# A change to a kernel

A Trainium2 kernel in Tile for eight cores. Each change is traced through the code before it is run; then its result is given, and at the end why.

## The inputs

From the reference program:

~~~python
D_MODEL = 1024
BATCH = 1
SEQ = 1024
DEPTH = 1
N_BRANCH = 4
BW = 256
EPS = 1e-6
RWKV_HEADS = 4
RWKV_HEAD = BW // RWKV_HEADS
RWKV_DECAY_LORA = 64
RWKV_A_LORA = 64
RWKV_SHIFT_WIDTH = 3 * BW + RWKV_DECAY_LORA + RWKV_A_LORA
RWKV_LN_EPS = 64e-5
HGRN_HEADS = 4
HGRN_EXPAND = BW // HGRN_HEADS
HGRN_VHEAD = BW // HGRN_HEADS
HGRN_CHUNK = 64
RET_HEADS = 4
RET_VHEAD = BW // RET_HEADS
RET_QKHEAD = RET_VHEAD // 2
RET_QK = RET_HEADS * RET_QKHEAD
RET_CHUNK = 128
ROPE_BASE = 10000.0
LRU_BLOCKS = 4
LRU_BLOCK = BW // LRU_BLOCKS
CONV_WIDTH = 4
LRU_C = 8.0
IN_SPLITS = (
    BW, BW, BW, RWKV_DECAY_LORA, RWKV_A_LORA, BW,
    BW, BW, BW, BW,
    RET_QK, RET_QK, BW, BW,
    BW, BW,
    N_BRANCH * D_MODEL,
)
IN_WIDTH = sum(IN_SPLITS)
kernel_name = "hybrid_rwkv7_hgrn2_retnet_rglru_trunk"
~~~

The reference program's inputs, by name, type and shape, before any split over the cores:

~~~text
x: bfloat16 [1, 1024, 1024]
c: bfloat16 [1, 1024]
norm_g: bfloat16 [1, 1024]
w_mod: bfloat16 [1, 1024, 3072]
b_mod: bfloat16 [1, 3072]
w_in: bfloat16 [1, 1024, 7552]
rwkv_mu: bfloat16 [1, 896]
rwkv_w0: bfloat16 [1, 256]
rwkv_w2: bfloat16 [1, 64, 256]
rwkv_a0: bfloat16 [1, 256]
rwkv_a2: bfloat16 [1, 64, 256]
rwkv_kk: bfloat16 [1, 256]
rwkv_ka: bfloat16 [1, 256]
rwkv_rk: bfloat16 [1, 256]
rwkv_ln_g: bfloat16 [1, 256]
rwkv_ln_b: bfloat16 [1, 256]
hgrn_lb: bfloat16 [1, 256]
hgrn_norm_g: bfloat16 [1, 256]
ret_norm_g: bfloat16 [1, 256]
lru_conv_w: bfloat16 [1, 4, 256]
lru_conv_b: bfloat16 [1, 256]
lru_wa: bfloat16 [1, 4, 64, 64]
lru_ba: bfloat16 [1, 256]
lru_wx: bfloat16 [1, 4, 64, 64]
lru_bx: bfloat16 [1, 256]
lru_lam: bfloat16 [1, 256]
w_branch: bfloat16 [1, 4, 256, 1024]
w_out: bfloat16 [1, 1024, 1024]
final_g: bfloat16 [1024]
~~~

## The kernel

This version passes the check below. Parts that the changes do not touch are left out, as marked.

~~~python
import ml_dtypes
import numpy as np
import concourse.bass as bass
from concourse import mybir
from concourse.libnrt import PhysicalAddress, get_dma_mask_from_physical, logical_to_physical_core_id
BF = mybir.dt.bfloat16
F32 = mybir.dt.float32
U16 = mybir.dt.uint16
AF = mybir.ActivationFunctionType
OP = mybir.AluOpType
ds = bass.ds
HALO = 4
W = 128 + HALO
LEVELS = (64, 32, 16, 8, 4, 2, 1)
def input_shard_spec():
    return {
        "x": (None, ("core_a", "core_b", "hbm"), None),
        "w_mod": (None, None, ("core_a", "core_b", "hbm")),
        "b_mod": (None, ("core_a", "core_b", "hbm")),
    }
class _Pack:
    def __init__(self):
        self.parts, self.at, self.n = [], {}, 0
    def add(self, name, arr):
        arr = np.asarray(arr, dtype=np.float64).reshape(128, -1)
        self.at[name] = (self.n, self.n + arr.shape[1])
        self.parts.append(arr)
        self.n += arr.shape[1]
    def array(self):
        return np.concatenate(self.parts, axis=1)
def _tables():
# ... lines 32 to 37 left out
    hm = np.zeros((128, 7, 64))
    for li, m in enumerate(LEVELS):
        c = np.arange(64)
        blk = c // m
# ... lines 42 to 85 left out
def kernel(tc, ins, outs):
    nc = tc.nc
    V, A, G, T = nc.vector, nc.scalar, nc.gpsimd, nc.tensor
# ... lines 89 to 96 left out
    with ExitStack() as es:
# ... lines 98 to 100 left out
        def S(shape, dt, name, tag=None):
            return sb.tile(shape, dt, name=name, tag=tag or name)
        def P2(name):
            return ps.tile([128, 512], F32, name=name, tag="mm", bufs=2)
        def PG(name):
            return ps.tile([128, 512], F32, name=name, tag="g", bufs=6)
# ... lines 107 to 122 left out
        win = ins["w_in"][0].rearrange("(k p) n -> p k n", p=128)
        gw = S([128, 4096], BF, "gw")
        ws = []
        off0 = pid_sp + ((pid_sp + 1) // 8) * 4
        off1 = pid_sp + 9 + (pid_sp + 6) // 8 + ((pid_sp + 5) // 8) * 4 + ((pid_sp + 3) // 8) * 4
        off2 = pid_sp + 7 + ((pid_sp + 6) // 8) * 6 + ((pid_sp + 4) // 8) * 4 + ((pid_sp + 2) // 8) * 3
        offs = (off0, off1, off2)
        def load_ws(q):
            w = gw[:, 1024 * q:1024 * q + 1024].rearrange("p (k n) -> p k n", k=8)
            ws.append(w)
            return nc.sync.dma_start(w, win[:, :, ds(nc.sync.snap(offs[q] * 128), 128)])
        load_ws(0)
        PR = S([37, 128], BF, "PR")
        at = {}
        r = 0
        for key, n in (("rwkv_mu", 7), ("rwkv_w0", 2), ("rwkv_a0", 2), ("rwkv_kk", 2), ("rwkv_ka", 2), ("rwkv_rk", 2),
                       ("lru_lam", 2), ("lru_conv_w", 8), ("lru_conv_b", 2), ("lru_ba", 2), ("lru_bx", 2),
                       ("hgrn_norm_g", 2), ("ret_norm_g", 2)):
            src = ins[key][0]
            src = src.flatten().rearrange("(r c) -> r c", c=128)
            nc.sync.dma_start(PR[r:r + n, :], src)
            at[key] = r
            r += n
        lora = S([128, 256], BF, "lora")
        nc.sync.dma_start(lora[0:64, :], ins["rwkv_w2"][0])
        nc.sync.dma_start(lora[64:128, :], ins["rwkv_a2"][0])
        load_ws(1)
        load_ws(2)
        CB = S([128, cb.n], BF, "CB")
        nc.sync.dma_start(CB[:], cb_d[:])
        CU = S([128, cu.n], U16, "CU")
        nc.sync.dma_start(CU[:], cu_d[:])
        def cbs(name):
            a, b = cb.at[name]
            return CB[:, a:b]
        xg = S([128, 2, 8, 4, 128], BF, "xg", tag="gH")
        modr = S([128, 8, 3], F32, "modr")
        dst = [S([128, 8, W], BF, "dst%d" % s) for s in range(3)]
        mgd = S([128, 8, 512], BF, "mgd")
        SRx = S([128, 8, 128], F32, "SRx")
        SR = SRx[:].bitcast(BF)
        SHx = S([128, 8, 102], F32, "SHx")
        SH = SHx[:].bitcast(BF)
        big = S([128, 2, 8, 512], BF, "big")
        cc = es.enter_context(tc.collective(
            replica_groups=[list(range(8))],
            shared_outs=[xg[:], modr[:], dst[0][:], dst[1][:], dst[2][:], mgd[:], SRx[:], SHx[:], big[:]], sems=14))
        def gather(i, o, src):
            inc = cc.remote_dma_broadcast_einops(o[:], src[:], remote_sem=cc.sems[i], repeat="R p f -> S p R f")
            cc.wait_inc(cc.sems[i], 16, acquire=[o[:]])
        def a2a(i, o, src):
            cc.remote_dma_broadcast_einops(o[:], src, remote_sem=cc.sems[i], rearrange="R p S f -> S p R f")
            cc.wait_inc(cc.sems[i], 16, acquire=[o[:]])
        mh = S([128, 8], F32, "mh")
        G.memset(mh[:], -0.5)
        eps6 = S([128, 1], F32, "eps6")
        G.memset(eps6[:], 1e-6)
        eps64 = S([128, 1], F32, "eps64")
        G.memset(eps64[:], 64e-5)
        zeros = S([128, 512], BF, "zeros")
        def zero_ps(t, n):
            T.matmul(t[:, 0:n], lhsT=zeros[:, 0:128], rhs=zeros[:, 0:n], start=True, stop=True, skip_group_check=True)
        def mm(o, l, r_, start=True, stop=True):
            T.matmul(o, lhsT=l, rhs=r_, start=start, stop=stop, skip_group_check=True)
        def keep_warm(t, n, rhs=None):
            for _ in range(n):
                if rhs is None:
                    T.matmul(t[:, 0:512], lhsT=zeros[:, 0:128], rhs=zeros[:, 0:512], start=True, stop=True, skip_group_check=True)
                else:
                    T.matmul(t[:, 0:512], lhsT=ident, rhs=rhs, start=True, stop=True, skip_group_check=True)
        ALL = {mybir.EngineType.PE, mybir.EngineType.DVE, mybir.EngineType.Activation, mybir.EngineType.Pool}
        front = tc.manual_schedule(engines=ALL)
        front.__enter__()
# ... lines 196 to 199 left out
        cth = S([128, 8], F32, "cth")
        A.activation(cth[:], c_sb[:], AF.Tanh, scale=0.5)
        csl = S([128, 8], F32, "csl")
        V.scalar_tensor_tensor(csl[:], cth[:], 1.0, c_sb[:], OP.add, OP.mult)
# ... lines 204 to 206 left out
        scr = [wk.tile([128, 1024], BF, name="scr", tag="scr", bufs=2) for _ in range(2)]
# ... lines 208 to 214 left out
        V.tensor_scalar(dg[:], ident, rs[:], None, OP.mult)
        xl = gw[:, 3072:4096].rearrange("p (a k t) -> p a k t", a=2, k=4)
        modp = P2("modp")
        mods = S([128, 3], F32, "mods")
        sends = []
        def share(i, o, src):
            cc.remote_dma_broadcast_einops(o, src, remote_sem=cc.sems[i], repeat="R p k t -> S p R k t")
            sends.append(cc.last_trigger)
        tps = [PG("xtp") for _ in range(2)]
        for hf in range(2):
            for q in range(4):
                k = 4 * hf + q
                T.matmul(tps[hf][:, 128 * q:128 * q + 128], lhsT=xo[:, 128 * k:128 * k + 128], rhs=dg[:], start=True, stop=True)
        for hf in range(2):
            i_ = tps[hf][:].rearrange("p (q t) -> p q t", q=4)
            A.copy(xl[:, hf, 0:2], i_[:, 0:2])
            V.tensor_copy(xl[:, hf, 2:4], i_[:, 2:4])
        for i in range(3):
            for k in range(8):
                T.matmul(modp[:, i:i + 1], lhsT=wmod[:, k, 128 * i:128 * i + 128], rhs=sc[:, k:k + 1], start=(k == 0), stop=False, skip_group_check=True)
            T.matmul(modp[:, i:i + 1], lhsT=bm[0:1, 128 * i:128 * i + 128], rhs=one1[:], start=False, stop=True, skip_group_check=True)
        V.tensor_copy(mods[:], modp[:, 0:3])
        share(7, xg[:, 0], xl[:, 0])
        cc.remote_dma_broadcast_einops(modr[:], mods[:], remote_sem=cc.sems[0], repeat="R p f -> S p R f")
        share(8, xg[:, 1], xl[:, 1])
        last_send = sends[-1].ins
        cc.wait_inc(cc.sems[0], 16, acquire=[modr[:]])
        cc.wait_inc(cc.sems[7], 16, acquire=[xg[:, 0]])
        cc.wait_inc(cc.sems[8], 16, acquire=[xg[:, 1]])
        lw = S([128, 2, 2, 128], BF, "lw")
        G.memset(lw[:], 0.0)
        G.memset(zeros[:], 0.0)
        SC = S([128, 8, 128], BF, "SC")
# ... lines 248 to 260 left out
        LH = S([128, 2, 9], F32, "LH")
# ... lines 262 to 273 left out
        ngp = ps.tile([128, 1024], BF, name="ngp", tag="mm", bufs=2)
# ... lines 275 to 280 left out
        V.scalar_tensor_tensor(gk[:], md[:, 8:16], 1.0, ngt[:], OP.add, OP.mult)
        def hn(k):
            return xg[:, k // 4, :, k % 4, :]
        def modulate(k):
            if k % 4 == 2:
                A.activation(hn(k), hn(k), AF.Identity, bias=md[:, k:k + 1], scale=gk[:, k:k + 1])
            else:
                V.tensor_scalar(hn(k), hn(k), gk[:, k:k + 1], md[:, k:k + 1], OP.mult, OP.add)
        halves = [[(P2 if q == 0 else PG)("u%d" % q) for _ in range(2)] for q in range(3)]
        def project(q, ks):
            for k in ks:
                for hf in range(2):
                    T.matmul(halves[q][hf][:].rearrange("p (r t) -> p r t", r=4), lhsT=ws[q][:, k, :], rhs=hn(k)[:, 4 * hf:4 * hf + 4, :], start=(k == 0), stop=(k == 7), skip_group_check=True)
        def features(q):
            u = usrc[q]
            for hf in range(2):
                o = u[:, 4 * hf:4 * hf + 4, HALO:W]
                i_ = halves[q][hf][:].rearrange("p (q t) -> p q t", q=4)
                if hf == 0 or q == 2:
                    A.copy(o, i_)
                else:
                    V.tensor_copy(o, i_)
            (G if q == 2 else V).tensor_copy(u[:, 1:8, 0:HALO], u[:, 0:7, 128:W])
            a2a(1 + q, dst[q], u)
            return cc.last_trigger.ins
        def after(send, *dmas):
            for d in dmas:
                tc.add_manual_dep(d.ins, send.name, mybir.DependencyInfo(mybir.DependencyClass.Sync, mybir.DependencyReason.DATA), reason="load behind an exchange")
# ... lines 309 to 315 left out
        sent = features(0)
        wmg = big[:, 1]
        after(sent, nc.sync.dma_start(wmg, win[:, :, ds(nc.sync.snap(pid_sp * 512 + 3456), 512)]))
        prp = ps.tile([128, 1024], BF, name="prp", tag="mm", bufs=2)
        T.transpose(prp[:, 0:37], PR[:], ident[0:37, 0:37])
        PT = S([128, 37], F32, "PT")
        V.tensor_copy(PT[:], prp[:, 0:37])
        def par(key, i=0, n=1):
            return PT[:, at[key] + i:at[key] + i + n]
# ... lines 325 to 330 left out
        HP = S([128, 8], F32, "HP")
        V.tensor_scalar(HP[:, 0:4], PT[:, at["rwkv_w0"]:at["rwkv_w0"] + 4], 0.5, None, OP.mult)
        V.tensor_scalar(HP[:, 4:8], PT[:, at["lru_ba"]:at["lru_ba"] + 4], 0.5, None, OP.mult)
        KA = S([128, 4], F32, "KA")
        V.tensor_scalar(KA[:, 0:2], par("rwkv_ka", 0, 2), 0.5, None, OP.mult)
        V.tensor_scalar(KA[:, 2:4], par("rwkv_ka", 0, 2), -0.5, 1.0, OP.mult, OP.add)
        NG = S([128, 4], F32, "NG")
# ... lines 338 to 344 left out
        PC = S([128, 514], BF, "PC")
        gCs = S([128, 9], F32, "gCs")
        after(sent, nc.sync.dma_start(wl[:, :, 0:256], win[:, :, 1664:1920]),
              nc.sync.dma_start(wl[:, :, 256:512], win[:, :, 2432:2688]),
              nc.sync.dma_start(PC[:], pc_d[ds(pid_sp, 1), :, :].rearrange("o p f -> p (o f)")),
              nc.sync.dma_start(gCs[:], gc_d[ds(pid_sp, 1), :, :].rearrange("o p f -> p (o f)")))
        for gi, key in enumerate(("lru_wa", "lru_wx")):
            wv = ins[key][0].rearrange("(p h) i j -> h i p j", h=2)
            for hf in range(2):
# ... lines 354 to 359 left out
        SUM = SUMx[:].bitcast(BF)
        SUHx = S([128, 102], F32, "SUHx")
        SUH = SUHx[:].bitcast(BF)
        SUHf = SUHx[:, 96:102]
        mxa, mxb = P2("mxa"), P2("mxb")
        def shifted(o, q):
            mm(o, ident, d0[:, q, cur], start=True, stop=False)
            mm(o, mud[:, q, 0, :], d0[:, q, prev], start=False, stop=False)
            mm(o, mud[:, q, 1, :], d0[:, q, cur], start=False, stop=True)
        shifted(mxa[:, 256:384], 6)
        for p in range(2):
# ... lines 371 to 374 left out
        tw = S([128, 128], BF, "tw")
        A.activation(tw[0:64, :], mxa[0:64, 256:384], AF.Tanh)
        V.tensor_copy(tw[64:128, :], mxa[64:128, 256:384])
        ksq = S([128, 256], BF, "ksq")
        for p in range(2):
            A.activation(ksq[:, 128 * p:128 * p + 128], k_[:, p, :], AF.Square, scale=par("rwkv_kk", p))
        knp = PG("knp")
        for p in range(2):
# ... lines 383 to 395 left out
        for p in range(2):
            A.activation(th[:, 0, p, :], zps[0][:, 128 * p:128 * p + 128], AF.Tanh, bias=HP[:, p:p + 1], scale=0.5)
        for p in range(2):
            A.activation(kk0[:, p, :], k_[:, p, :], AF.Identity, scale=par("rwkv_kk", p))
        for p in range(2):
            A.activation(th[:, 1, p, :], zps[1][:, 128 * p:128 * p + 128], AF.Tanh, bias=HP[:, 2 + p:3 + p], scale=0.5)
        rv = S([128, 4, 128], BF, "rv")
        r_, v_ = rv[:, 0:2, :], rv[:, 2:4, :]
        c_dec = -0.5 * float(np.exp(-0.5))
        lwt = wk.tile([128, 256], F32, name="lwt", tag="tf", bufs=8)
# ... lines 406 to 410 left out
        E2 = S([128, 2, 128], F32, "E2")
        A.activation(E2[:], bt[:, :, 1:129], AF.Exp, scale=-1.0)
        A.copy(rv[:].rearrange("p a t -> p (a t)"), mxb[:])
        fr = [d0[:, 7, cur], d1[:, 2, cur]]
        fa = wk.tile([128, 2, 128], F32, name="fa", tag="tf", bufs=8)
        sp = S([128, 8], F32, "sp")
        khg = S([128, 2, 128], BF, "khg")
        for p in range(2):
            A.activation(fa[:, p, :], fr[p], AF.Softplus, scale=-1.0)
        A.activation(sp[:, 0:2], par("lru_lam", 0, 2), AF.Softplus, scale=-1.0)
        rnb = S([128, 4, 64], BF, "rnb")
        V.tensor_copy(rnb[:], rn[:].unsqueeze(2).to_broadcast([128, 4, 64]))
# ... lines 423 to 426 left out
        am = wk.tile([128, 2, 128], F32, name="am", tag="tf", bufs=8)
        V.tensor_scalar(am[:], th[:, 1], -0.5, -0.5, OP.mult, OP.add)
        kk = S([128, 2, 128], BF, "kk")
        V.tensor_tensor(kk[:].rearrange("p a b -> p (a b)"), kkf, rnp[:, 0:256], OP.mult)
        AR = S([128, 2, 2, 128], BF, "AR")
        V.tensor_tensor(AR[:, :, 0, :], kk[:], E3[:, :, 0:128], OP.mult)
        nka = S([128, 2, 128], BF, "nka")
        V.tensor_tensor(nka[:], kk[:], am[:], OP.mult)
        KB = S([128, 2, 2, 128], BF, "KB")
        V.tensor_tensor(KB[:, 0], nka[:], E2[:], OP.mult)
        masks = {}
        def hr(h):
            return slice(64 * (h % 2), 64 * (h % 2) + 64), h // 2
        def byhalf(t, hf):
            return t.rearrange("p (a b) t -> p a b t", b=2)[:, :, hf]
        for n in ("lt", "le", "m1", "m1t"):
            a, b = cu.at[n]
            masks[n] = CU[:, a:b].unsqueeze(1).to_broadcast([128, 2, 128])
        sab = [PG("sab") for _ in range(2)]
        for hf in range(2):
            rows = slice(64 * hf, 64 * hf + 64)
            for p in range(2):
                mm(sab[hf][:, 128 * p:128 * p + 128], KB[rows, 0, p, :], AR[rows, p, 0, :])
            for p in range(2):
                mm(sab[hf][:, 256 + 128 * p:384 + 128 * p], AR[rows, p, 0, :], KB[rows, 0, p, :])
        features_done = features(2)
        hno = S([128, 8, 128], BF, "hno", tag="gM")
        for hf in range(2):
            A.copy(hno[:, 4 * hf:4 * hf + 4, :].unsqueeze(1), xg[:, hf, ds(pid_a, 1), :, :])
        for p in range(2):
            A.activation(khg[:, p, :], fr[p], AF.Tanh, scale=-0.5)
        for w_, n, lo in ((-1, "lt", 0), (0, "m1", 256), (1, "m1t", 0)):
            for hf in range(2):
                V.copy_predicated(byhalf(SC[:, 0:4], hf) if w_ < 0 else DD0[:, :, w_, hf, :], masks[n], sab[hf][:, lo:lo + 256].rearrange("p (a t) -> p a t", a=2))
        mgs = gw[:].rearrange("p (r n) -> p r n", r=8)
        box = {}
        def gate_start(j):
            mp = box["mgp"] = P2("mgp")
            for k in range(8):
                T.matmul(mp[:], lhsT=hn(k)[:, j, :], rhs=wmg[:, k, :], start=(k == 0), stop=(k == 7))
        def gate_end(j):
            A.activation(mgs[:, j, :], box["mgp"][:], AF.Tanh, scale=0.5)
        def merge_gate(j):
            gate_start(j)
            gate_end(j)
        gate_start(0)
        front.__exit__(None, None, None)
        mid = tc.manual_schedule(engines={mybir.EngineType.DVE, mybir.EngineType.Activation, mybir.EngineType.Pool})
        mid.__enter__()
        wb = S([128, 8, 1024], BF, "wb", tag="gX")
        lng = S([128, 256], BF, "lng")
        lnb = S([128, 256], BF, "lnb")
        fg = S([128, 1024], BF, "fg")
        after(features_done, nc.sync.dma_start(lng[:], ins["rwkv_ln_g"][0].partition_broadcast(128)),
              nc.sync.dma_start(lnb[:], ins["rwkv_ln_b"][0].partition_broadcast(128)),
              nc.sync.dma_start(wb[:], ins["w_branch"][0].rearrange("b (p q) n -> q (b p) n", q=128)),
              nc.sync.dma_start(fg[:], ins["final_g"][:].partition_broadcast(128)))
        wo_d = ins["w_out"][0].rearrange("(k p) n -> p k n", p=128)
        woa = usw[:].rearrange("p (k n) -> p k n", k=4)
        after(features_done, nc.sync.dma_start(woa, wo_d[:, 0:4]))
        def off_block(m, eng):
            t = wk.tile([128, 4, 128], BF, name="offb", tag="offb", bufs=3)
            eng.tensor_tensor(t[:], SC[:, 0:4], cbs("inv%d" % m).unsqueeze(1).to_broadcast([128, 4, 128]), OP.mult)
            box[m] = t
        def evac(st, o, i_):
            if st == 0:
                A.copy(o, i_)
            else:
                V.tensor_copy(o, i_)
        def level(m, fill_a=None, fill_b=None):
            off, new = box[m], {}
            with tc.high_priority():
                banks = []
                for st in range(2):
                    Dc, Dt = box["D", st], box["Dt", st]
                    p1, x2 = PG("p1"), PG("x2")
                    for h in range(2):
                        mm(p1[:, 128 * h:128 * h + 128], off[:, 2 * st + h, :], Dc[:, h, :])
                    if st == 0:
                        mm(x2[:], ident, box["DD", st].rearrange("p w h t -> p (w h t)"), start=True, stop=True)
                    banks.append((p1, x2))
                for st in range(2):
                    Dc, Dt = box["D", st], box["Dt", st]
                    p1, x2 = banks[st]
                    P1 = wk.tile([128, 2, 128], BF, name="P1", tag="P1%d" % st, bufs=2)
                    evac(st, P1[:].rearrange("p h t -> p (h t)"), p1[:, 0:256])
                    for h in range(2):
                        if m != 64:
                            mm(x2[:, 128 * h:128 * h + 128], Dt[:, h, :], P1[:, h, :], start=st == 1, stop=True)
                    for h in range(2):
                        mm(x2[:, 256 + 128 * h:384 + 128 * h], P1[:, h, :], Dt[:, h, :], start=st == 1, stop=True)
            if m < 32:
                off_block(4 * m, G)
            if fill_a:
                fill_a()
            with tc.high_priority():
                for st in range(2):
                    new[st] = wk.tile([128, 2, 2, 128], BF, name="DD", tag="DD%d" % st, bufs=2)
# ... lines 525 to 537 left out
        def keep(st, t):
            box["DD", st], box["D", st], box["Dt", st] = t, t[:, 0], t[:, 1]
# ... lines 540 to 553 left out
        tpp = ps.tile([128, 8, 128], BF, name="tpp", tag="g", bufs=6)
# ... lines 555 to 557 left out
        VT = S([128, 256], BF, "VT")
        A.copy(VT[:], tpp[:, 0:2, :].rearrange("p a b -> p (a b)"))
        AAV = S([128, 4, 2, 64], BF, "AAV")
# ... lines 561 to 567 left out
        KE = S([128, 8, 2, 128], BF, "KE")
        yc = S([128, 2, 128], BF, "yc")
        lt = S([128, 2, 2, 128], F32, "lt")
        la = wk.tile([128, 2, 128], F32, name="la", tag="tf", bufs=8)
        ltn = wk.tile([128, 2, 128], F32, name="ltn", tag="tf", bufs=8)
        mult = wk.tile([128, 2, 128], F32, name="mult", tag="tf", bufs=8)
# ... lines 574 to 576 left out
        RS = S([128, 4, 128], BF, "RS")
        VL = S([128, 512], BF, "VL")
# ... lines 579 to 585 left out
        QT = S([128, 2, 128], BF, "QT")
        box["Kt"] = Kt
        SG = S([128, 8, 128], BF, "SG")
        gt = S([128, 8, 128], BF, "gt")
        QE = El
        def score_rb():
            t = [PG("score") for _ in range(2)]
            for hf in range(2):
                rows = slice(64 * hf, 64 * hf + 64)
                for p in range(2):
                    mm(t[hf][:, 128 * p:128 * p + 128], KB[rows, 0, p, :], AR[rows, p, 1, :])
                V.copy_predicated(byhalf(SC[:, 4:8], hf), masks["le"], t[hf][:, 0:256].rearrange("p (a t) -> p a t", a=2))
        ltle = CU[:, cu.at["lt"][0]:cu.at["le"][1]].unsqueeze(1).to_broadcast([128, 2, 256])
        def score_k(hf):
            rows = slice(64 * hf, 64 * hf + 64)
            t = box["sk"] = PG("score")
            for p in range(2):
                mm(t[:, 256 * p:256 * p + 256], KB[rows, 1, p, :], AR[rows, p, :, :].rearrange("k a t -> k (a t)"))
        def score_k_end(hf):
            V.copy_predicated(SCk[:].rearrange("p (a b) s t -> p a b (s t)", b=2)[:, :, hf], ltle, box["sk"][:].rearrange("p (a t) -> p a t", a=2))
        def level_decays():
            for li, m in enumerate(LEVELS):
                bv = b_.rearrange("p a (n w) -> p (a n) w", w=2 * m)
                dv = Dl[:, li].rearrange("p a (n w) -> p (a n) w", w=2 * m)
                ref = bv[:, :, m - 1:m].to_broadcast([128, 128 // m, m])
                G.tensor_tensor(dv[:, :, 0:m], ref, bv[:, :, 0:m], OP.subtract)
                G.tensor_tensor(dv[:, :, m:2 * m], bv[:, :, m:2 * m], ref, OP.subtract)
        def weigh_keys(a, b):
            V.tensor_tensor(KE[:, a:b], El[:, a:b], khg[:].unsqueeze(1).to_broadcast([128, b - a, 2, 128]), OP.mult)
        def weigh_queries(a, b):
            V.tensor_tensor(QE[:, a:b], El[:, a:b], qh.unsqueeze(1).to_broadcast([128, b - a, 2, 128]), OP.mult)
        iyt = wk.tile([128, 2, 128], F32, name="iyt", tag="tf", bufs=8)
        iy = wk.tile([128, 2, 128], F32, name="iy", tag="tf", bufs=8)
        def f2a():
            score_k(0)
        def f2b():
# ... lines 622 to 629 left out
            for p in range(2):
                for j in range(4):
                    T.matmul(xcp[:, 128 * p:128 * p + 128], lhsT=cwd[:, 2 * j + p, :], rhs=d1[:, 5 + p, HALO - 3 + j:HALO - 3 + j + 128], start=(j == 0), stop=(j == 3))
            vlp = box["vlp"] = P2("vlp")
            for k in range(8):
                T.matmul(vlp[:], lhsT=hno[:, k, :], rhs=wl[:, k, :], start=(k == 0), stop=(k == 7))
        def f4b():
# ... lines 637 to 646 left out
            for gi in range(2):
                for p in range(2):
                    q = 2 * gi + p
                    mm(lgp[:, 128 * q:128 * q + 128], lw[:, gi, p, :], yc[:, p, :])
            gate_start(1)
        def lru_gate(gi):
            for p in range(2):
                q = 2 * gi + p
                A.activation(lt[:, gi, p, :], box["lgp"][:, 128 * q:128 * q + 128], AF.Tanh, bias=HP[:, 4 + q:5 + q], scale=0.5)
        def f8a():
            A.copy(AAV[:, :, 1, :], box["avp"][:, 0:256].rearrange("p (h d) -> p h d", h=4))
            rc = wk.tile([128, 2, 128], F32, name="rc", tag="tf", bufs=8)
            G.tensor_tensor(rc[:], d1[:, 3:5, cur], PC[:, 0:256].rearrange("p (a b) -> p a b", a=2), OP.mult)
            box["rc"] = rc
            level_decays()
        def f8b():
            lru_gate(0)
            lru_gate(1)
            for p in range(2):
                V.scalar_tensor_tensor(rk[:, p, :], r_[:, p, :], par("rwkv_rk", p), kp[:, p, :], OP.mult, OP.mult)
            gate_end(1)
            tpq = box["tpq"] = ps.tile([128, 8, 128], BF, name="tpq", tag="g", bufs=6)
            for p in range(2):
# ... lines 670 to 672 left out
            mm(rp[:, 0:256], cbs("rot"), d1[:, 3:5, cur])
            gate_start(2)
        def f16b():
            A.activation(Elf[:, 1792:2304], Dlf[:, 1792:2304], AF.Exp)
            A.activation(ltn[:, 0, :], lt[:, 0, 0, :], AF.Tanh, bias=sp[:, 4:5], scale=sp[:, 4:5])
            A.activation(ltn[:, 1, :], lt[:, 0, 1, :], AF.Tanh, bias=sp[:, 5:6], scale=sp[:, 5:6])
            V.tensor_copy(BKt[:].rearrange("p a h d -> p (a h d)"), box["tpq"][:, 0:4, :].rearrange("p a b -> p (a b)"))
            rsn = wk.tile([128, 2, 128], F32, name="rsn", tag="tf", bufs=8)
# ... lines 681 to 685 left out
            G.tensor_tensor(Qbd[:], rq[:, 0, :].unsqueeze(1).to_broadcast([128, 4, 128]), cbs("hd4").unsqueeze(2).to_broadcast([128, 4, 128]), OP.mult)
            gate_end(2)
            bnp = box["bnp"] = PG("bnp")
            for p in range(2):
                mm(bnp[:, 2 * p:2 * p + 2], rk[:, p, :], cbs("ind2"))
            htp = box["htp"] = ps.tile([128, 8, 128], BF, name="htp", tag="g", bufs=6)
            for p in range(2):
                T.transpose(htp[:, p, :], KE[:, 7, p, :], ident)
            T.transpose(htp[:, 2, :], rq[:, 1, :], ident)
            gate_start(3)
            A.activation(Elf[:, 0:1024], Dlf[:, 0:1024], AF.Exp)
            weigh_keys(0, 4)
        def f32a():
            for p in range(2):
                A.activation(la[:, p, :], lt[:, 0, p, :], AF.Exp, bias=sp[:, 6 + p:7 + p], scale=sp[:, 6 + p:7 + p])
            weigh_queries(0, 4)
        def f32b():
            lden = wk.tile([128, 2, 128], F32, name="lden", tag="tf", bufs=8)
            V.tensor_tensor(lden[:], la[:], la[:], OP.mult)
            V.scalar_tensor_tensor(mult[:], lden[:], 1.0, ltn[:], OP.add, OP.mult)
            bon = wk.tile([128, 4, 64], F32, name="bon", tag="tf", bufs=8)
            V.tensor_tensor(bon[:], VT[:].rearrange("p (h d) -> p h d", h=4), box["bnp"][:, 0:4].unsqueeze(2).to_broadcast([128, 4, 64]), OP.mult)
            V.tensor_tensor(bnf[:], bon[:].rearrange("p h d -> p (h d)"), lnb[:], OP.add)
            A.copy(Kt[:], box["htp"][:, 0:3, :].rearrange("p a b -> p (a b)"))
            gate_end(3)
            dqp = box["dqp"] = PG("dqp")
            for p in range(2):
                mm(dqp[:, 2 * p:2 * p + 2], qkp[:, p, :], cbs("ind2"))
            rsc = box["rsc"] = PG("rsc")
            mm(rsc[:], rq[:, 1, :], Qbd[:].rearrange("p a b -> p (a b)"))
            gate_start(4)
            for q in range(2, 6):
                G.tensor_scalar(SG[:, q, :], d2[:, q, cur], NG[:, q - 2:q - 1], None, OP.mult)
            A.activation(Elf[:, 1024:1792], Dlf[:, 1024:1792], AF.Exp)
            weigh_keys(4, 7)
            G.tensor_tensor(iyt[:], lt[:, 1], yc[:], OP.mult)
            G.tensor_tensor(iy[:], iyt[:], yc[:], OP.add)
        def f64a():
            weigh_queries(4, 7)
            V.tensor_tensor(QE[:, 8], El[:, 8], qh, OP.mult)
        gate_end(0)
        level(2, f2a, f2b)
        level(4, None, f4b)
        level(8, f8a, f8b)
        level(16, None, f16b)
        level(32, f32a, f32b)
        level(64, f64a)
        mid.__exit__(None, None, None)
        mid = tc.manual_schedule(engines=ALL)
        mid.__enter__()
        WU = S([128, 4, 2, 64], BF, "WU")
        WUf = WU[:].rearrange("p h a d -> p (h a d)")
        lu = wk.tile([128, 2, 128], F32, name="lu", tag="tf", bufs=8)
        wup = [PG("wup") for _ in range(2)]
        def gates():
            for j in range(5, 8):
                mp = P2("mgp")
                for k in range(8):
                    T.matmul(mp[:], lhsT=hn(k)[:, j, :], rhs=wmg[:, k, :], start=(k == 0), stop=(k == 7))
                    if k < 7:
                        yield
                A.activation(mgs[:, j, :], mp[:], AF.Tanh, scale=0.5)
                yield
        for h in range(4):
            mm(wup[h // 2][:, 128 * (h % 2):128 * (h % 2) + 128], box["Dt", h // 2][:, h % 2, :], AAV[:, h].rearrange("p a d -> p (a d)"))
        A.copy(WUf[:, 0:256], wup[0][:, 0:256])
        V.tensor_copy(WUf[:, 256:512], wup[1][:, 0:256])
        gates = gates()
        def fill(n):
            for _ in range(n):
                next(gates, None)
        fill(2)
        gp = PG("gp")
        zero_ps(gp, 256)
        for h in range(4):
            rows, p = hr(h)
            mm(gp[rows, 64 * p:64 * p + 64], BKt[:, 1, h, :], VT[:, 64 * h:64 * h + 64], start=False)
        hg = PG("hg")
        for h in range(4):
            p, hf = h // 2, h % 2
            mm(hg[64 * hf:64 * hf + 64, 64 * p:64 * p + 64], box["Kt"][:, 64 * h:64 * h + 64], VL[:, 64 * h:64 * h + 64])
        for h in range(4):
            rows, p = hr(h)
            mm(gp[rows, 64 * p:64 * p + 64], BKt[:, 0, h, :], WU[:, h, 1, :], start=False)
            mm(gp[rows, 128 + 64 * p:192 + 64 * p], WU[:, h, 0, :], BKt[:, 0, h, :], start=False)
        for h in range(4):
            mm(hg[32 * h:32 * h + 32, 128:192], box["Kt"][:, 256 + 32 * h:256 + 32 * h + 32], VL[:, 256 + 64 * h:256 + 64 * h + 64])
        A.activation(mult[:], mult[:], AF.Sqrt)
        gate_end(4)
        V.tensor_copy(SUM[:, 128:256], gp[:, 0:128])
        for p in range(2):
            V.scalar_tensor_tensor(SUM[:, 64 * p:64 * p + 64], cbs("id64"), E3[:, p, 128:129], gp[:, 128 + 64 * p:192 + 64 * p], OP.mult, OP.add)
        V.tensor_tensor(dV[:], VL[:, 0:256].rearrange("p (h d) -> p h d", h=4), box["dqp"][:, 0:4].unsqueeze(2).to_broadcast([128, 4, 64]), OP.mult)
        V.tensor_tensor(RS[:], box["rsc"][:].rearrange("p (a b) -> p a b", a=4), cbs("causal").unsqueeze(1).to_broadcast([128, 4, 128]), OP.mult)
        for p in range(2):
            V.tensor_tensor_scan(lA[:, p, :], la[:, p, :], zf[:], 1.0, OP.mult, OP.add)
        gather(5, SRx, SUMx)
        V.tensor_scalar(mult[:, :, 0:1], mult[:, :, 0:1], PC[:, 512:513], None, OP.max)
        V.scalar_tensor_tensor(lu[:], iy[:], 0.5, mult[:], OP.mult, OP.mult)
        V.tensor_copy(SUH[:, 0:128], hg[:, 0:128])
        V.tensor_scalar(SUH[:, 128:192], hg[:, 128:192], gCs[:, 0:1], None, OP.mult)
        for p in range(2):
            V.tensor_tensor_scan(lh[:, p, :], la[:, p, :], lu[:, p, :], 0.0, OP.mult, OP.add)
        V.tensor_copy(SUHf[:, 2:4], lA[:, :, 127])
# ... lines 790 to 810 left out
        gtb = wk.tile([128, 8, 128], BF, name="gtb", tag="scr", bufs=2)
# ... lines 812 to 814 left out
        def local_scores(h):
            p, hf = h // 2, h % 2
            rows = slice(64 * hf, 64 * hf + 64)
            sps = PG("sps")
            for li, m in enumerate(LEVELS):
                qv = QE[rows, li, p, :].rearrange("k (n s w) -> k n s w", s=2, w=m)[:, :, 1, :]
                mm(sps[:, 64 * li:64 * li + 64], KE[rows, li, p, :], qv)
            spss.append(sps)
        def local_mask(h):
            V.tensor_tensor(Pm[:, h, :], spss[h][:, 0:448], cbs("hmask"), OP.mult)
        def local_values(h):
            p, hf = h // 2, h % 2
            rows = slice(64 * hf, 64 * hf + 64)
            for li, m in enumerate(LEVELS):
                ov = op[rows, 128 * p:128 * p + 128].rearrange("v (n s w) -> v n s w", s=2, w=m)[:, :, 1, :]
                mm(ov, VL[:, 64 * h:64 * h + 64], Pm[:, h, 64 * li:64 * li + 64], start=False)
# ... lines 831 to 842 left out
        for p in range(2):
            V.tensor_tensor_scan(LH[:, p, 1:9], SRf[:, :, 2 + p], SRf[:, :, 4 + p], 0.0, OP.mult, OP.add)
        gpieces = [lambda q=q: A.activation(gt[:, q:q + 2, :], d2[:, q:q + 2, cur], AF.Tanh, scale=0.5) for q in (2, 4, 0)]
        gpieces.append(lambda: A.activation(gt[:, 6, :], d1[:, 7, cur], AF.Tanh, scale=0.5))
        gpieces.append(lambda: A.activation(gt[:, 7, :], d2[:, 6, cur], AF.Tanh, scale=0.5))
        between = {2: lambda: local_scores(3), 3: lambda: local_values(0), 4: lambda: local_values(1), 5: lambda: local_values(2), 6: lambda: local_values(3)}
        for c in range(1, 7):
            cp = PG("cp")
            mm(cp[:, 0:128], ident, SR[:, c, 128:256], start=True, stop=True)
            for p in range(2):
                mm(cp[:, 64 * p:64 * p + 64], MTbd[:, c, p, :], Sst[:, c, p, :], start=False, stop=True)
            A.copy(Sst[:, c + 1].rearrange("k p d -> k (p d)"), cp[:, 0:128])
            if gpieces:
# ... lines 856 to 866 left out
                V.scalar_tensor_tensor(HRst[:, c + 1, q, :], HRst[:, c, q, :], SRf[:, c, q:q + 1], SH[:, c, 64 * q:64 * q + 64], OP.mult, OP.add)
        RW = S([128, 8, 64], F32, "RW", tag="gE")
        G.tensor_tensor(RW[:], SH[:, :, 128:192], gCs[:, 1:9].unsqueeze(2).to_broadcast([128, 8, 64]), OP.mult)
        G.tensor_tensor(RW[:, 0:4], RW[:, 0:4], RW[:, 4:8], OP.add)
        G.tensor_tensor(RW[:, 0:2], RW[:, 0:2], RW[:, 2:4], OP.add)
        for h in range(4):
            rows = slice(32 * h, 32 * h + 32)
            G.tensor_tensor(Rbd[rows, h, :], RW[rows, 0, :], RW[rows, 1, :], OP.add)
        for hf in range(2):
            rows = slice(64 * hf, 64 * hf + 64)
            A.copy(Sbd[rows].rearrange("k p (a d) -> k p a d", a=2)[:, :, hf, :], Sst[rows, ds(pid_a, 1), :, :].rearrange("k o p d -> k (o p) d"))
        hin = S([128, 2, 1], F32, "hin")
        A.copy(hin[:], LH[:, :, ds(pid_a, 1)])
        gbc = S([128, 1024], BF, "gbc")
        for hf in range(2):
            gbp = PG("gbp")
            for q in range(4):
                mm(gbp[:, 128 * q:128 * q + 128], gtb[:, 4 * hf + q, :], ident)
            A.copy(gbc[:, 512 * hf:512 * hf + 512], gbp[:])
        for hf in range(2):
            rows = slice(64 * hf, 64 * hf + 64)
            A.copy(Hbd[rows].rearrange("k p (a d) -> k p a d", a=2)[:, :, hf, :], HRst[rows, ds(pid_a, 1), 0:2, :].rearrange("k o p d -> k (o p) d"))
        for p in range(2):
            mm(yp[:, 128 * p:128 * p + 128], QT[:, p, :], Sbd[:, p, :], start=False)
        for p in range(2):
            mm(op[:, 256 + 128 * p:256 + 128 * p + 128], Rbd[:, 2 * p:2 * p + 2, :].rearrange("k h d -> k (h d)"), rq[:, 0, :], start=False)
        fill(24)
        for pp in range(2):
            mm(op[:, 128 * pp:128 * pp + 128], Hbd[:, pp, :], QE[:, 8, pp, :], start=False)
        osq = S([128, 512], BF, "osq")
        A.activation(osq[:], op[:], AF.Square)
        gs = wk.tile([128, 4, 128], BF, name="gs", tag="offb", bufs=3)
        G.tensor_tensor(gs[:], gt[:, 2:6], SG[:, 2:6], OP.mult)
        G.tensor_tensor(SG[:, 2:6], SG[:, 2:6], gs[:], OP.add)
        a2a(4, mgd, mgs)
        wob = S([128, 4, 1024], BF, "wob", tag="gH")
        after(cc.last_trigger.ins, nc.sync.dma_start(wob[:], wo_d[:, 4:8]))
        wo = [woa[:, k] for k in range(4)] + [wob[:, k] for k in range(4)]
        mgf = mgd[:].rearrange("p r n -> p (r n)")
        V.scalar_tensor_tensor(SG[:, 6], gt[:, 6], 1.0, d1[:, 7, cur], OP.add, OP.mult)
        V.scalar_tensor_tensor(SG[:, 7], gt[:, 7], 1.0, d2[:, 6, cur], OP.add, OP.mult)
        V.scalar_tensor_tensor(SG[:, 0:2], gt[:, 0:2], 1.0, d2[:, 0:2, cur], OP.add, OP.mult)
        YT = S([128, 8, 128], BF, "YT")
        hss = []
        for p in range(2):
            hs = wk.tile([128, 128], F32, name="hs", tag="hs", bufs=2)
            V.scalar_tensor_tensor(hs[:], lA[:, p, :], hin[:, p, :], lh[:, p, :], OP.mult, OP.add)
            hss.append(hs)
        for p in range(2):
            V.scalar_tensor_tensor(YT[:, 6 + p, :], hss[p][:], 0.5, SG[:, 6 + p, :], OP.mult, OP.mult)
        zs, gbs = {}, {}
        def rows_of(b, pool):
            zs[b] = []
            for hf in range(2):
                z = pool("z")
                for p in range(2):
                    T.matmul(z[:], lhsT=YT[:, 2 * b + p, :], rhs=wb[:, 2 * b + p, 512 * hf:512 * hf + 512], start=(p == 0), stop=(p == 1))
                zs[b].append(z)
        rows_of(3, P2)
        omp = PG("omp")
        orn = S([128, 8], F32, "orn")
        for q in range(4):
            mm(omp[:, 2 * q:2 * q + 2], osq[:, 128 * q:128 * q + 128], cbs("ind2"))
        A.activation(orn[:], omp[:, 0:8], AF.Sqrt, bias=eps6[:], scale=1.0 / 64)
        st = S([128, 4, 6], F32, "st")
        mv = S([128, 4, 2], F32, "mv")
        rsd = S([128, 4], F32, "rsd")
        nbs = S([128, 4], F32, "nbs")
        yn = S([128, 256], BF, "yn")
        for h in range(4):
            V.bn_stats(st[:, h, :], yp[:, 64 * h:64 * h + 64])
        for h in range(4):
            V.bn_aggr(mv[:, h, :], st[:, h, :])
# ... lines 940 to 943 left out
        for t in mtps:
            keep_warm(t, 1)
            zero_ps(t, 512)
        onb = S([128, 8, 64], BF, "onb")
        onp = PG("onp")
        ytp = ps.tile([128, 8, 128], BF, name="ytp", tag="g", bufs=6)
        def heads_a():
            V.reciprocal(orn[:], orn[:])
            V.tensor_copy(onb[:], orn[:].unsqueeze(2).to_broadcast([128, 8, 64]))
            for q in range(4):
                mm(onp[:, 128 * q:128 * q + 128], onb[:, 2 * q:2 * q + 2, :].rearrange("p h d -> p (h d)"), ident)
            V.reciprocal(rsd[:], rsd[:])
            V.scalar_tensor_tensor(nbs[:], mv[:, :, 0], -1.0, rsd[:], OP.mult, OP.mult)
            for h in range(4):
                A.activation(yn[:, 64 * h:64 * h + 64], yp[:, 64 * h:64 * h + 64], AF.Identity, bias=nbs[:, h:h + 1], scale=rsd[:, h:h + 1])
        def heads_b():
            for q in range(2):
                V.tensor_tensor(YT[:, 2 + 2 * q:4 + 2 * q, :].rearrange("p a b -> p (a b)"), onp[:, 256 * q:256 * q + 256], onS[:, 256 * q:256 * q + 256], OP.mult)
        def heads_n():
            V.tensor_tensor(yn[:], yn[:], lng[:], OP.mult)
            V.tensor_tensor(yn[:], yn[:], bnf[:], OP.add)
        def heads_t():
            for p in range(2):
                T.transpose(ytp[:, p, :], yn[:, 128 * p:128 * p + 128], ident)
        def heads_c():
            V.scalar_tensor_tensor(YT[:, 0:2, :], ytp[:, 0:2, :], 0.5, SG[:, 0:2, :], OP.mult, OP.mult)
        def gated(b, halves=(0, 1)):
            if b not in gbs:
                if b == 2:
                    gbs[b] = [wk.tile([128, 512], BF, name="gh", tag="offb", bufs=3)[:] for _ in range(2)]
                else:
                    gb = wk.tile([128, 1024], BF, name="gb", tag="scr", bufs=2)
                    gbs[b] = [gb[:, 0:512], gb[:, 512:1024]]
            for hf in halves:
                V.scalar_tensor_tensor(gbs[b][hf], mgf[:, 1024 * b + 512 * hf:1024 * b + 512 * hf + 512], 1.0, zs[b][hf][:], OP.add, OP.mult)
        def mt_warm(n):
            for i in range(n):
                mm(mtps[i % 2][:], zeros[:, 0:128], zeros[:], start=False)
        def gather_up(b):
            for hf in range(2):
                for n in range(4):
                    mm(mtps[hf][:, 128 * n:128 * n + 128], gbs[b][hf][:, 128 * n:128 * n + 128], ident, start=False)
        mt_warm(2)
        heads_a()
        heads_b()
        mt_warm(2)
        gated(3, (0,))
        heads_n()
        gated(3, (1,))
        rows_of(1, PG)
        heads_t()
        rows_of(2, P2)
        gated(1, (0,))
        heads_c()
        gated(1, (1,))
        gather_up(3)
        rows_of(0, PG)
        gated(2)
        gather_up(1)
        gated(0)
        gather_up(2)
        gather_up(0)
        MT = S([128, 8, 128], BF, "MT", tag="gM")
        for hf in range(2):
            A.activation(MT[:, 4 * hf:4 * hf + 4, :].rearrange("p a b -> p (a b)"), mtps[hf][:], AF.Copy, scale=0.5)
        hh = S([128, 1024], F32, "hh", tag="gA")
        fss = S([128, 3], F32, "fss")
        scr = wk.tile([128, 1024], BF, name="scr", tag="scr", bufs=2)
        blocks = (slice(0, 512), slice(512, 896), slice(896, 1024))
        for i, cols in enumerate(blocks):
            n = cols.stop - cols.start
            z = P2("oz")
            for k in range(8):
                T.matmul(z[:, 0:n], lhsT=MT[:, k, :], rhs=wo[k][:, cols], start=(k == 0), stop=(k == 7))
            V.tensor_tensor(hh[:, cols], z[:, 0:n], gbc[:, cols], OP.mult)
            V.tensor_tensor(hh[:, cols], hh[:, cols], xo[:, cols], OP.add)
            A.activation(scr[:, cols], hh[:, cols], AF.Square, scale=1.0 / 32, accum_out=fss[:, i:i + 1])
            if i == 0:
                G.tensor_tensor(hh[:, cols], hh[:, cols], fg[:, cols], OP.mult)
# ... lines 1023 to 1028 left out
        obs = [S([128, 512], BF, "ob%d" % hf) for hf in range(2)]
        A.activation(obs[0][:], hh[:, 0:512], AF.Copy, scale=frs[:])
        V.tensor_scalar(obs[1][:], hh[:, 512:1024], frs[:], None, OP.mult)
        mid.__exit__(None, None, None)
        land = big[:].rearrange("p a r n -> p (a r n)").rearrange("p (h r n) -> p h r n", h=2, r=8)
        def engines(src, dst_):
            return get_dma_mask_from_physical(src % 128, dst_ % 128)
        def cores(arm):
            base = arm.logical - arm.logical % 8
            return [logical_to_physical_core_id(base + r, arm.node_id_4) for r in range(8)]
        of = out[0].rearrange("(r p) (h n) -> p h r n", p=128, h=2)
        for hf in (1, 0):
            (nc.sync if hf else nc.scalar).dma_start(of[:, hf, 0, :], obs[hf][:])
        for arm in tc.SwitchCoreId([mybir.EngineType.Pool]):
            node, rank = cores(arm), arm.logical % 8
            root = PhysicalAddress.from_phys(node[0], node_id=arm.node_id_4)
            if rank:
                for hf in (1, 0):
                    cc.remote_dma(land[:, hf, rank, :], obs[hf][:], remote_sem=cc.sems[10 + 2 * (rank // 4) + hf], pid=root.pnc, routing_id=root.rid, dma_engine_mask=engines(node[rank], node[0]))
        for lo, hi in ((1, 4), (4, 8)):
            for hf in (1, 0):
                for arm in tc.SwitchCoreId([mybir.EngineType.Pool]):
                    node, rank = cores(arm), arm.logical % 8
                    if rank == 0:
                        cc.wait_inc(cc.sems[10 + 2 * (lo // 4) + hf], sum(engines(n, node[0]).bit_count() for n in node[lo:hi]), acquire=[land[:, hf, lo:hi, :]])
                (nc.sync if hf else nc.scalar).dma_start(of[:, hf, lo:hi], land[:, hf, lo:hi])
~~~

## The check

Each version is built for the chip and then run in the instruction-level simulator with its race detector on. The run must end, and the outputs must be finite and agree with the reference within bounds. A version can fail by a data race, a semaphore race, a deadlock, NaN or inf, wrong values, a read of memory that it has not written, or a refusal by the build. The simulator fills memory that was never written with NaN and refuses most reads of bytes that still belong to an earlier tile. Tile gives a tile its slot at its first write; tiles of one tag take their slots in the order in which the code first writes them, while other ready work may be reordered; a deadlock over slots is found when the kernel is built. The race detector takes semaphore waits and drains, with what follows from them, as order. Queue order serves between TensorE's matmuls and transposes, except in the row-tile case below; on another engine it does not order a compute instruction's write after an earlier compute instruction's read, whatever the distance. It also counts as data races, when nothing orders them, two engines on one PSUM bank and 32-partition quadrant, reads included; two matmuls from different row tiles of one tiling mode into one bank and quadrant; and two Pool instructions in which different Q7 cores both read or both write the same 16 partitions, the cores being counted from each operand's start partition. A wait on an engine's compute instruction covers its earlier compute instructions. Most reads of SBUF or PSUM bytes last written under another tensor's name are refused, padding included.

## Change 1, to the kernel above

~~~diff
--- before.py
+++ after.py
@@ -158,7 +158,7 @@
         xg = S([128, 2, 8, 4, 128], BF, "xg", tag="gH")
         modr = S([128, 8, 3], F32, "modr")
         dst = [S([128, 8, W], BF, "dst%d" % s) for s in range(3)]
-        mgd = S([128, 8, 512], BF, "mgd")
+        mgd = S([128, 2, 8, 256], BF, "mgd")
         SRx = S([128, 8, 128], F32, "SRx")
         SR = SRx[:].bitcast(BF)
         SHx = S([128, 8, 102], F32, "SHx")
@@ -458,14 +458,23 @@
         for w_, n, lo in ((-1, "lt", 0), (0, "m1", 256), (1, "m1t", 0)):
             for hf in range(2):
                 V.copy_predicated(byhalf(SC[:, 0:4], hf) if w_ < 0 else DD0[:, :, w_, hf, :], masks[n], sab[hf][:, lo:lo + 256].rearrange("p (a t) -> p a t", a=2))
-        mgs = gw[:].rearrange("p (r n) -> p r n", r=8)
+        mgs = gw[:].rearrange("p (a r n) -> p a r n", a=2, r=8)
         box = {}
-        def gate_start(j):
+        def gate_steps(g):
             mp = box["mgp"] = P2("mgp")
-            for k in range(8):
-                T.matmul(mp[:], lhsT=hn(k)[:, j, :], rhs=wmg[:, k, :], start=(k == 0), stop=(k == 7))
-        def gate_end(j):
-            A.activation(mgs[:, j, :], box["mgp"][:], AF.Tanh, scale=0.5)
+            for q in range(2):
+                for k in range(8):
+                    T.matmul(mp[:, 256 * q:256 * q + 256], lhsT=hn(k)[:, (2 * g + q) % 8, :], rhs=wmg[:, k, 256 * (g // 4):256 * (g // 4) + 256], start=(k == 0), stop=(k == 7), skip_group_check=True)
+                    yield
+        def gate_start(g):
+            for _ in gate_steps(g):
+                pass
+        def gate_end(g):
+            j = 2 * g % 8
+            A.activation(mgs[:, g // 4, j:j + 2, :], box["mgp"][:].rearrange("p (r n) -> p r n", r=2), AF.Tanh, scale=0.5)
+        def gate_send(half):
+            cc.remote_dma_broadcast_einops(mgd[:, half], mgs[:, half], remote_sem=cc.sems[(6, 4)[half]], rearrange="R p S f -> S p R f")
+            cc.wait_inc(cc.sems[(6, 4)[half]], 16, acquire=[mgd[:, half]])
         def merge_gate(j):
             gate_start(j)
             gate_end(j)
@@ -720,6 +729,7 @@
             weigh_keys(4, 7)
             G.tensor_tensor(iyt[:], lt[:, 1], yc[:], OP.mult)
             G.tensor_tensor(iy[:], iyt[:], yc[:], OP.add)
+            gate_send(0)
         def f64a():
             weigh_queries(4, 7)
             V.tensor_tensor(QE[:, 8], El[:, 8], qh, OP.mult)
@@ -738,21 +748,18 @@
         lu = wk.tile([128, 2, 128], F32, name="lu", tag="tf", bufs=8)
         wup = [PG("wup") for _ in range(2)]
         def gates():
-            for j in range(5, 8):
-                mp = P2("mgp")
-                for k in range(8):
-                    T.matmul(mp[:], lhsT=hn(k)[:, j, :], rhs=wmg[:, k, :], start=(k == 0), stop=(k == 7))
-                    if k < 7:
-                        yield
-                A.activation(mgs[:, j, :], mp[:], AF.Tanh, scale=0.5)
-                yield
+            for g in range(5, 8):
+                for n, _ in enumerate(gate_steps(g)):
+                    if n == 15:
+                        gate_end(g)
+                    yield
         for h in range(4):
             mm(wup[h // 2][:, 128 * (h % 2):128 * (h % 2) + 128], box["Dt", h // 2][:, h % 2, :], AAV[:, h].rearrange("p a d -> p (a d)"))
         A.copy(WUf[:, 0:256], wup[0][:, 0:256])
         V.tensor_copy(WUf[:, 256:512], wup[1][:, 0:256])
         gates = gates()
         def fill(n):
-            for _ in range(n):
+            for _ in range(2 * n):
                 next(gates, None)
         fill(2)
         gp = PG("gp")
@@ -898,11 +905,10 @@
         gs = wk.tile([128, 4, 128], BF, name="gs", tag="offb", bufs=3)
         G.tensor_tensor(gs[:], gt[:, 2:6], SG[:, 2:6], OP.mult)
         G.tensor_tensor(SG[:, 2:6], SG[:, 2:6], gs[:], OP.add)
-        a2a(4, mgd, mgs)
+        gate_send(1)
         wob = S([128, 4, 1024], BF, "wob", tag="gH")
         after(cc.last_trigger.ins, nc.sync.dma_start(wob[:], wo_d[:, 4:8]))
         wo = [woa[:, k] for k in range(4)] + [wob[:, k] for k in range(4)]
-        mgf = mgd[:].rearrange("p r n -> p (r n)")
         V.scalar_tensor_tensor(SG[:, 6], gt[:, 6], 1.0, d1[:, 7, cur], OP.add, OP.mult)
         V.scalar_tensor_tensor(SG[:, 7], gt[:, 7], 1.0, d2[:, 6, cur], OP.add, OP.mult)
         V.scalar_tensor_tensor(SG[:, 0:2], gt[:, 0:2], 1.0, d2[:, 0:2, cur], OP.add, OP.mult)
@@ -975,7 +981,7 @@
                     gb = wk.tile([128, 1024], BF, name="gb", tag="scr", bufs=2)
                     gbs[b] = [gb[:, 0:512], gb[:, 512:1024]]
             for hf in halves:
-                V.scalar_tensor_tensor(gbs[b][hf], mgf[:, 1024 * b + 512 * hf:1024 * b + 512 * hf + 512], 1.0, zs[b][hf][:], OP.add, OP.mult)
+                V.scalar_tensor_tensor(gbs[b][hf].rearrange("p (a n) -> p a n", a=2), mgd[:, :, 2 * b + hf, :], 1.0, zs[b][hf][:].rearrange("p (a n) -> p a n", a=2), OP.add, OP.mult)
         def mt_warm(n):
             for i in range(n):
                 mm(mtps[i % 2][:], zeros[:, 0:128], zeros[:], start=False)
~~~

### Trace

1. The diff, hunk by hunk.
- `mgd` changes from `[128, 8, 512]` to `[128, 2, 8, 256]` in BF, the same 8192 bytes per partition. It stays in `shared_outs`.
- `mgs` is a view of `gw`, now `(a r n)` with a=2, r=8, n=256. `gate_steps(g)` becomes a generator that allocates a `P2` tile (tag "mm", 2 slots), stores it in `box["mgp"]` and issues 16 matmuls. `gate_start`, `gate_end` and the new `gate_send` are built around it, with semaphores 6 and 4.
- `gate_send(0)` is added at the end of `f32b`.
- `gates()` now iterates `gate_steps(g)` for g = 5..7 and calls `gate_end(g)`. `fill(n)` advances 2n steps.
- `a2a(4, mgd, mgs)` becomes `gate_send(1)`, and `mgf` is dropped.
- `gated` reads `mgd[:, :, 2 * b + hf, :]`.

2. Is the new indexing the same mathematics? For g=0 the token blocks are 0 and 1 with weight columns 0:256. For g=3 they are 6 and 7. For g=4, `(2 * g + q) % 8` gives 0 and 1 with columns 256:512, and g=7 gives 6 and 7. `j = 2 * g % 8` parses as (2g)%8, so it gives 0, 2, 4, 6, 0, 2, 4, 6, matching the blocks. The exchange sends `mgs[:, half, S]` to core S, which places it at `mgd[:, half, R]`. Formerly column 1024b + 512hf + n meant R = 2b + hf. The new operand reads R = 2b + hf with a and n spanning 2 x 256 columns, and the `zs` and output views split 512 the same way. The layout is consistent.

3. Do two accumulation groups in one bank harm each other? Within one group g, q=0 runs k=0..7 to completion, then q=1 starts with `start=True`. The Trainium skill's PSUM page says that `first_mm` clears bits over the bank and not data, and the q=0 columns are not accumulated into again. The 256-column outputs at offsets 0 and 256 stay in one bank, so the sums are sound when the whole group has been issued.

4. Does the `gw` aliasing break? Half 0 covers columns 0:2048 and half 1 covers 2048:4096. `ws[0..2]` occupy 0:3072 and `xl` occupies 3072:4096. `gate_end(0)` comes after `features(2)`, whose projections were the last weight readers, and Tile orders the overwrite on the same tensor `gw`. The `xl` sends are likewise tracked through `gw`. No unwritten bytes of `mgs` half 0 are sent, provided `gate_end(0..3)` precede the send. They do: 0 before `level(2, ...)`, 1 in `f8b`, 2 in `f16b`, 3 in `f32b`, and then `gate_send(0)`.

5. Is `box["mgp"]` the right tile at each `gate_end`? The pairs run so:
- `gate_start(0)`, then `gate_end(0)` before the levels;
- `gate_start(1)` in `f4b`, `gate_end(1)` in `f8b`;
- `gate_start(2)` at the end of `f8b`, `gate_end(2)` in `f16b`;
- `gate_start(3)` in `f16b`, `gate_end(3)` in `f32b`;
- `gate_start(4)` in `f32b`, after `gate_end(3)`.
Up to here each end sees its own group's tile.

The end for group 4 is much later: `A.activation(mult[:], mult[:], AF.Sqrt)` followed by `gate_end(4)`. Between `gate_start(4)` and that line stand `gates = gates()` and `fill(2)`.

6. What does `fill(2)` do now? It calls `next(gates, None)` four times. The first call enters `gates()` with g=5 and calls `gate_steps(5)`, whose first statement is `mp = box["mgp"] = P2("mgp")`. In the old version `gates()` kept `mp = P2("mgp")` local and left `box["mgp"]` alone. So after the first step `box["mgp"]` names group 5's tile. The four steps issue:
- step 1: q=0, k=0, columns 0:256, start=True;
- step 2: q=0, k=1;
- step 3: q=0, k=2;
- step 4: q=0, k=3.
No step with q=1 has been issued, so columns 256:512 of that tile are unwritten.

7. Does any other `fill` come before `gate_end(4)`? The lines from `fill(2)` to `gate_end(4)` are all printed: `gp`, `zero_ps`, the `hg` matmuls, the `gp` matmuls, the second `hg` loop and the Sqrt. None advances the generator. So `gate_end(4)` executes `A.activation(mgs[:, 1, 0:2, :], box["mgp"][:]...)` on group 5's tile, over all 512 columns.

Columns 0:256 hold a partial sum over k=0..3 of token block 2. Columns 256:512 were never written under this tile's name. The slot is one of two of tag "mm", which earlier tiles such as `vlp` and `mgp` of groups 0 to 4 have used, so these bytes still belong to an earlier tile. The check refuses such a read, and no bytes were written under the new name that could excuse it.

8. Could scheduling move the read after the q=1 matmuls? The section is under `tc.manual_schedule(engines=ALL)`, and dependencies follow code order. Group 5's later matmuls come after the read in the code and must wait for it as write after read. Tile therefore fixes the read after four matmuls and before the rest. It is neither a race nor a deadlock: the PE waits for ScalarE, and ScalarE needs only the four matmuls.

9. What of group 4's own tile? It is written 16 times and never read, so its slot frees after the last matmul. `mgs[:, 1, 0:2]` would get group 5's data instead of token blocks 0 and 1. Even if the read were allowed, cores 0 and 1 would receive wrong gate values.

10. Semaphores. `gate_send(0)` uses `cc.sems[6]`. The printed uses are 0, 5, 7, 8, 1..3 through `a2a(1 + q, ...)`, 10..13 at the end, and 4. `SHx` also needs an exchange, whose call is not printed (lines 790 to 810), so whether it takes 6 or 9 cannot be told. If it shared 6, two exchanges would meet on one semaphore. That exchange is placed after `gate_end(4)` in the code in any case.

11. Could `gate_send(0)` deadlock? Each core issues its send before its wait, and the send needs only `gate_end(0..3)`, which do not depend on a peer's later work. No cycle follows from the printed lines.

12. Other hunks. `n == 15` calls `gate_end(g)` after the sixteenth matmul while `box["mgp"]` is still group g's, which is right for 5, 6 and 7. The three groups have 48 steps, as the later fills must drain. `fill(24)` alone offers 48 more calls after the first 4, so all are done before `gate_send(1)`.

13. Weighing. The certain fault is `gate_end(4)` reading group 5's tile through the shared `box["mgp"]`, half of it unwritten, on every schedule and every core. Wrong gate values would be a second effect, met later. A possible sharing of semaphore 6 is unseen, and its other use comes later in the code. The forecast is a refused read of PSUM bytes that the tile never wrote.

Verdict before the run: it reads memory that it has not written, or goes out of bounds (chance of passing: 3 in 100).

### Result

The version read memory that it had not written, or went out of bounds.

~~~text
concourse.bass_interp.WorkerFailure: Worker process crashed during simulation: 1 (exit code 1), 2 (exit code 1), 3 (exit code 1), 4 (exit code 1), 5 (exit code 1), 6 (exit code 1), 7 (exit code 1), 8 (exit code 1)
Worker 1 raised RuntimeError: Attempt to read data for psum tensor mgp_969 (id: 67) accessed memory that's potentially conflicting with
- mgp_844 (line 104, id: 53)
(The other workers' errors are in this exception's `raised`, and on stderr.)
~~~

## Trying a fix

Steps 6 and 7 found this: mgp_969 (id 67) is group 5's tile, read by gate_end(4), and mgp_844 (id 53, allocated at line 104 in P2) is likely group 3's, the slot's earlier owner. A repair must bind each gate_end(g) to its own group's tile; keying box by g does.

~~~diff
--- before.py
+++ after.py
@@ -462,5 +462,5 @@
         box = {}
         def gate_steps(g):
-            mp = box["mgp"] = P2("mgp")
+            mp = box["mgp", g] = P2("mgp")
             for q in range(2):
                 for k in range(8):
@@ -472,5 +472,5 @@
         def gate_end(g):
             j = 2 * g % 8
-            A.activation(mgs[:, g // 4, j:j + 2, :], box["mgp"][:].rearrange("p (r n) -> p r n", r=2), AF.Tanh, scale=0.5)
+            A.activation(mgs[:, g // 4, j:j + 2, :], box["mgp", g][:].rearrange("p (r n) -> p r n", r=2), AF.Tanh, scale=0.5)
         def gate_send(half):
             cc.remote_dma_broadcast_einops(mgd[:, half], mgs[:, half], remote_sem=cc.sems[(6, 4)[half]], rearrange="R p S f -> S p R f")
~~~

gate_end(4) now reads group 4's tile after its sixteen matmuls, whatever fill(2) allocates. Groups 4 and 5 hold the two mm slots together, as in the passing kernel, and group 6 comes only after gate_end(5), so no slot deadlock should arise. The remaining risk is semaphore 6: if a left-out exchange uses it as well, an increment race that the crash hid would show. The early half exchange has also not yet run to its end. Chance of passing: 80 in 100.

The patched version passed the check.

The run confirms that reading group 4's own tile removes the refused read, and that two "mm" slots suffice; the patched version was not run on a chip. The patch cures the fault: it adds no wait and gives up no part of the change. Naming group 3 as the earlier owner rested partly on left-out lines, and no message confirms it. The forecast's risk on semaphore 6 rested on left-out lines too; the check reported no race there. No other printed line uses the old key.

## Why change 1 failed

The deciding rule is the check's: most reads of bytes that still belong to an earlier tile are refused, and here the bytes are columns 256:512. Before the change, `gates()` kept `mp = P2("mgp")` local and passed it to its own activation, so `box["mgp"]` still held group 4's tile. By the code a chip would be harmed too (not run): `mgs[:, 1, 0:2]` would take a half-finished sum of token block 2 and stale bytes.

The trace in hindsight. The forecast was right, and steps 6 and 7 decided it. The recount agrees: 16 steps per group, 48 for groups 5 to 7, 4 taken by `fill(2)` and 48 more calls offered by `fill(24)`. Step 10 rested on left-out lines, because the exchange of `SHx` is not printed; the patched version keeps `cc.sems[(6, 4)[half]]` and passed, so the check reported no race on semaphore 6. The same pass answers step 11's deadlock question for the build and simulator. The wrong gate values of step 9 have the same cause, and the patched version does not have them.

To carry over. When a generator replaces code that held its tile in a local name, and stores it under a shared key instead, check every consumer that runs after the generator's first step: it may read a newer, partly written tile.
